# A change to a kernel

A Trainium2 kernel in raw Bass. Each change is traced through the code before it is run; then its result is given, and at the end why.

## The inputs

From the reference program:

~~~python
D_MODEL = 1024
BATCH = 1
SEQ = 256
DEPTH = 2
DEC_BATCH = 1
DEC_SEQ = 32
PAST_LEN = 256
CHUNK = 64
D_RNN = D_MODEL
RNN_BLOCKS = 16
RNN_BW = D_RNN // RNN_BLOCKS
CONV_W = 4
RG_C = 8.0
HEAD_DIM = 64
N_Q_HEADS = D_MODEL // HEAD_DIM
N_KV_HEADS = 2
GQA = N_Q_HEADS // N_KV_HEADS
WINDOW = 128
WIN_CHUNKS = WINDOW // CHUNK
ROPE_THETA = 10000.0
N_EXPERTS = 64
TOP_K = 8
N_GROUPS = 8
TOPK_GROUPS = 4
D_EXPERT = 256
D_SHARED = 256
ROUTED_SCALE = 2.5
MOE_BLOCK = 128
DN_ALPHA = (2 * DEPTH) ** 0.25
DN_BETA = (8 * DEPTH) ** -0.25
LN_EPS = 1e-5
Q_OFF = D_RNN
K_OFF = Q_OFF + N_Q_HEADS * HEAD_DIM
V_OFF = K_OFF + N_KV_HEADS * HEAD_DIM
GR_OFF = V_OFF + N_KV_HEADS * HEAD_DIM
GA_OFF = GR_OFF + D_MODEL
IN_COLS = GA_OFF + D_MODEL
kernel_name = 'hawk_swa_moe_streaming_step'
~~~

The reference program's inputs, by name, type and shape:

~~~text
x_prompt: float32 [1, 256, 1024]
x_sample: float32 [1, 32, 1024]
cache_k: float32 [2, 1, 128, 2, 64]
cache_v: float32 [2, 1, 128, 2, 64]
state_h: float32 [2, 1, 1024]
state_conv: float32 [2, 1, 3, 1024]
w_in: float32 [2, 1024, 4352]
conv_w: float32 [2, 4, 1024]
conv_b: float32 [2, 1024]
w_a: float32 [2, 16, 64, 64]
b_a: float32 [2, 1024]
w_x: float32 [2, 16, 64, 64]
b_x: float32 [2, 1024]
a_param: float32 [2, 1024]
sinks: float32 [2, 16]
w_br_rnn: float32 [2, 1024, 1024]
w_br_attn: float32 [2, 1024, 1024]
w_out: float32 [2, 1024, 1024]
ln1_g: float32 [2, 1024]
ln1_b: float32 [2, 1024]
w_router: float32 [2, 1024, 64]
e_bias: float32 [2, 64]
w1: float32 [2, 64, 1024, 256]
w3: float32 [2, 64, 1024, 256]
w2: float32 [2, 64, 256, 1024]
ws1: float32 [2, 1024, 256]
ws3: float32 [2, 1024, 256]
ws2: float32 [2, 256, 1024]
ln2_g: float32 [2, 1024]
ln2_b: float32 [2, 1024]
~~~

## The kernel

This version passes the check below. Parts that the changes do not touch are left out, as marked.

~~~python
from contextlib import ExitStack
import concourse.bass as bass
from concourse import mybir
F32 = mybir.dt.float32
F32R = mybir.dt.float32r
I32 = mybir.dt.int32
ALU = mybir.AluOpType
ACT = mybir.ActivationFunctionType
AX_X = mybir.AxisListType.X
P = 128
D = 1024
KC = D // P
TP, TS = 256, 32
T = TP + TS
TOK = [(0, 128), (128, 128), (256, 32)]
NT = len(TOK)
HD = 64
NQ = D // HD
NKV = 2
CONV_W = 4
RG_C = 8.0
NE, TOPK, NG, TOPG = 64, 8, 8, 4
EPG = NE // NG
DE = 256
ME = DE // P
ROUTED_SCALE = 2.5
SCALE = HD ** -0.5
# ... lines 28 to 30 left out
LN_EPS = 1e-5
# ... lines 32 to 35 left out
CAP = 64
QUAD = 4
# ... lines 38 to 41 left out
U = US + TS
V_CW, V_CB, V_BA, V_BX, V_AP, V_G1, V_B1, V_G2, V_B2, V_H0, V_CS = 0, 4, 5, 6, 7, 8, 9, 10, 11, 12, 13
# ... lines 44 to 50 left out
BIG = 1.0e30
MARK = -3.0e38
Z_RNN, Z_Q, Z_K, Z_V, Z_LRU, Z_GATE, Z_OUT, Z_FILL1, Z_SH2, Z_FILL2, Z_N = 0, 8, 16, 17, 18, 34, 50, 58, 66, 74, 82
Z_HALF = Z_N // 2
Z_FIRST = KC // 2
PIECES = ([("in", 256 * j) for j in range(4)] + [("q", j) for j in range(4)] + [("in", K_OFF)]
          + [("in", GR_OFF + 256 * j) for j in range(8)]
          + [(n, 256 * j) for j in range(4) for n in ("br_rnn", "br_attn")]
          + [("out", 256 * j) for j in range(4)] + [("router", 0), ("s1", 0), ("s3", 0), ("s2", 0)])
ND = len(PIECES)
D_IN, D_Q, D_KV, D_G, D_BR, D_OUT, D_ROUTER = 0, 4, 8, 9, 17, 25, 29
# ... lines 62 to 69 stand in the diff
def z_count(L, i):
    return Z_FIRST + L * Z_HALF + i // 2
def build(nc, inp, out, depth, alpha):
    with ExitStack() as ctx:
        def sb(name, shape, dt=F32, scope=ctx):
            return scope.enter_context(nc.sbuf_tensor(name, shape, dt))
        def sem(name):
            return ctx.enter_context(nc.semaphore(name))
        ps = ctx.enter_context(nc.psum_tensor("ps", [P, 8, 512], F32))
        cst = sb("cst", [P, NCONST])
        C = {k: cst[:, C_AT[k]:C_AT[k] + w] for k, w in CONSTS.items()}
        ident = C["ident"]
        experts = sb("experts", [P, QUAD, 3, KC * DE])
        dense = sb("dense", [P, RING, KC * 256])
        xT = sb("xT", [P, KC, T])
        prm_all = sb("prm_all", [P, depth, NV * KC])
        prm = sb("prm", [P, NV * KC])
        gperm_all = sb("gperm_all", [P, depth, 2, KC])
        gperm = sb("gperm", [P, 2, KC])
        ebias_all = sb("ebias_all", [P, depth, NE])
        ebias = sb("ebias", [P, NE])
        sink_all = sb("sink_all", [P, depth, NQ])
        kcT_all = sb("kcT_all", [P, depth, WIN])
        kcT = sb("kcT", [P, WIN])
        vc_all = sb("vc_all", [P, depth, NKV * HD])
# ... lines 95 to 99 left out
        mv = sb("mv", [P, NT, 2])
# ... lines 101 to 109 left out
        qT = sb("qT", [P, KC, T], scope=s1)
# ... lines 111 to 113 left out
        S = sb("S", [P, 2, 2, 3 * P], scope=s1)
# ... lines 115 to 117 left out
        tmp = sb("tmp", [P, 2, U], scope=s1)
        st = sb("st", [P, 8, KC], scope=s1)
        ats = sb("ats", [P, 2, 5, 4], scope=s1)
# ... lines 121 to 124 left out
        gr_s = B1f[:, 0:KC * T].rearrange("p (c t) -> p c t", c=KC)
        ga_s = B3f[:, 0:KC * T].rearrange("p (c t) -> p c t", c=KC)
        hT = B2f[:, 0:KC * T].rearrange("p (c t) -> p c t", c=KC)
        mT = B4f[:, 0:KC * T].rearrange("p (c t) -> p c t", c=KC)
        yP = hT
        u_, a_, gx_, gl_ = (f[:, 0:KC * U].rearrange("p (c t) -> p c t", c=KC) for f in (B2f, B2f, B3f, B4f))
        uF, aF, gxF, glF = (f[:, 0:KC * U] for f in (B2f, B2f, B3f, B4f))
# ... lines 132 to 161 left out
        gsl = sb("gsl", [P, 2], scope=s2)
        ffT = sb("ffT", [P, KC, T], scope=s2)
# ... lines 164 to 170 stand in the diff
        dense_in = [sem(f"dense_in{s}") for s in range(RING)]
        w13_in = [sem(f"w13_in{e}") for e in range(QUAD)]
# ... lines 173 to 175 left out
        z_ready = [sem(f"z_ready{b}") for b in range(2)]
        z_free = [sem(f"z_free{b}") for b in range(2)]
# ... lines 178 to 180 left out
        xc_used = sem("xc_used")
        own = sem("dve_own")
# ... lines 183 to 188 left out
        gxu = sem("gxu")
        a_and_t = sem("a_and_t")
        m2_ready = sem("m2_ready")
# ... lines 192 to 200 left out
        s_scores = sem("s_scores")
        s_masked = sem("s_masked")
        s_max = sem("s_max")
        s_exp = sem("s_exp")
        s_norm = sem("s_norm")
        sam_pT = sem("sam_pT")
        s_pT = sem("s_pT")
        s_pT_kept = sem("s_pT_kept")
# ... lines 209 to 214 stand in the diff
        tok_act = sem("tok_act")
        tok_dve = sem("tok_dve")
        y_rows = sem("y_rows")
        var_ready = sem("var_ready")
# ... lines 219 to 238 left out
        w2_done = sem("w2_done")
# ... lines 240 to 248 left out
        wait_carried = {e.engine: sem(f"wait_carried{i}") for i, e in enumerate((nc.sync, nc.gpsimd, nc.tensor, nc.scalar, nc.vector))}
# ... lines 250 to 253 left out
        def _(sp):
            sp.dma_start(cst[:, :], inp["consts"]).then_inc(consts_in, 16)
            xp = inp["x_prompt"].rearrange("b (t p) d -> p (b t) d", p=P)
            sp.dma_start(tok[:, 0:2, :], xp).then_inc(x_in, 16)
            sp.dma_start(tok[0:TS, 2, :], inp["x_sample"].rearrange("b t d -> (b t) d")).then_inc(x_in, 16)
            def wait_piece_used(L, d):
                kind, at = PIECES[d]
                j = {D_IN: d, D_Q: d - D_Q, D_G: d - D_G}
                if d < D_Q:
                    i = Z_RNN + 2 * d + 1
                elif d < D_KV:
                    i = Z_Q + 2 * (d - D_Q) + 1
                elif d == D_KV:
                    i = Z_V
# ... lines 268 to 274 stand in the diff
                elif kind == "router":
                    sp.wait_ge(logits, L + 1)
                    return
                else:
                    sp.wait_ge(sh_ready, L * 2 + (1 if kind == "s1" else 2))
                    return
                sp.wait_ge(z_ready[i % 2], z_count(L, i) + 1)
            def load_piece(L, d):
                kind, at = PIECES[d]
# ... lines 284 to 289 left out
                else:
                    sp.wait_ge(z_ready[1], Z_FIRST + L * Z_HALF - (Z_N - Z_SH2 - KC) // 2)
# ... lines 292 to 301 left out
                elif kind == "router":
                    dst = slot[:, 0:KC * NE].rearrange("p (k c) -> p k c", k=KC)
                    sp.dma_start(dst, rows(inp["w_router"])).then_inc(s, 16)
                elif kind == "s2":
                    dst = slot.rearrange("p (m c) -> p m c", m=ME)
                    sp.dma_start(dst, rows(inp["ws2"])).then_inc(s, 16)
                else:
                    w = {"in": "w_in", "br_rnn": "w_br_rnn", "out": "w_out", "s1": "ws1", "s3": "ws3"}[kind]
                    sp.dma_start(full, rows(inp[w])[:, :, at:at + 256]).then_inc(s, 16)
            def load_w13(L, i, u):
                for e in (2 * u, 2 * u + 1):
                    at = L * NE + i * QUAD + e
                    for j, w in enumerate(("w1", "w3")):
                        src = inp[w].rearrange("l e (p k) c -> (l e) p (k c)", k=KC)[bass.ds(at, 1)]
                        sp.dma_start(experts[:, e, j, :], src.rearrange("o p x -> p (o x)")).then_inc(w13_in[e], 16)
            def load_w2(L, i, u):
                for e in (2 * u, 2 * u + 1):
                    at = L * NE + i * QUAD + e
                    src = inp["w2"].rearrange("l e (m p) c -> (l e) p m c", p=P)[bass.ds(at, 1)]
                    dst = experts[:, e, 2, :].rearrange("p (m c) -> p m c", m=ME)
                    sp.dma_start(dst, src.rearrange("o p m c -> p (o m) c")).then_inc(w2_in[e], 16)
            done = sp.alloc_register("quads_done")
            sp.reg_mov(done, 0)
            with sp.Fori(0, depth) as L:
# ... lines 326 to 337 stand in the diff
                with sp.Fori(1, nr * NQUAD) as t:
                    for u in range(2):
                        sp.wait_ge(w13_done, FREE + (q0 + t) * 2 + (u - 1))
                        load_w13(L, t % NQUAD, u)
                        sp.wait_ge(w2_done, FREE + (q0 + t) * 4 + (2 * u - 2))
                        load_w2(L, t % NQUAD, u)
# ... lines 344 to 349 stand in the diff
                carry_wait(pool)
                nc.gpsimd.memset(wax[:, :, :, :], 0.0).then_inc(wax_zero, 1)
                pool.wait_ge(wax_zero, L + 1)
                carry_wait(pool)
                for j, w in enumerate(("w_x", "w_a")):
                    src = inp[w][bass.ds(L, 1)].rearrange("l (c g) i o -> g i (l c) o", g=2)
                    for g in range(2):
                        pool.dma_start(wax[g * HD:g * HD + HD, j, :, g * HD:g * HD + HD], src[g]).then_inc(wax_in, 16)
                pool.wait_ge(z_free[Z_V % 2], z_count(L, Z_V) + 1)
# ... lines 359 to 361 left out
                pool.dma_start(rows(out["v_sample"]), v[0:TS, 2, :]).then_inc(kv_stored, 16)
# ... lines 363 to 365 left out
                pool.dma_start(rows(out["k_sample"]), k_rows[0:TS, 1, :]).then_inc(kv_stored, 16)
# ... lines 367 to 382 left out
        def _(pe):
            mm, transpose = nc.tensor.matmul, nc.tensor.transpose
            def bank_of(L, i):
                pe.wait_ge(z_free[i % 2], z_count(L, i))
                return ps[:, i % 2, :]
            def over_features(bank, d, col, rhs, n):
                w = dense[:, d % RING, :].rearrange("p (k c) -> p k c", k=KC)
                for k in range(KC):
                    last = mm(bank[:, 0:n], w[:, k, col:col + P], rhs(k), start=k == 0, stop=k == KC - 1)
                return last
            def piece(L, d):
                pe.wait_ge(dense_in[d % RING], piece_landed(L, d))
            def fill_xT(wait):
                for c in range(KC):
                    wait(c)
                    for t, (at, n) in enumerate(TOK):
                        last = transpose(ps[:, c % 2, at:at + n], tok[0:n, t, c * P:c * P + P], ident[0:n, 0:n])
                    last.then_inc(z_ready[c % 2], 1)
            def to_tokens(src):
                for t, (at, n) in enumerate(TOK):
                    for h in range(2):
                        for c in range(4):
                            last = transpose(ps[0:n, 2 + 2 * t + h, c * P:c * P + P], src[:, 4 * h + c, at:at + n], ident)
                        last.then_inc(tok_ps, 1)
# ... lines 407 to 420 stand in the diff
                xk = lambda k: xT[:, k, :]
                for b in range(2):
                    pe.wait_ge(z_free[b], Z_FIRST + L * Z_HALF)
                for m in range(KC):
                    if m % 2 == 0:
                        piece(L, D_IN + m // 2)
                    over_features(bank_of(L, Z_RNN + m), D_IN + m // 2, m % 2 * P, xk, T).then_inc(z_ready[m % 2], 1)
                for c in range(KC):
# ... lines 429 to 431 left out
                    bank = bank_of(L, Z_Q + c)
                    over_features(bank, d, c % 2 * P, xk, T).then_inc(z_ready[c % 2], 1)
                piece(L, D_KV)
                over_features(bank_of(L, Z_K), D_KV, 0, xk, T).then_inc(z_ready[Z_K % 2], 1)
                bank = bank_of(L, Z_V)
                w = dense[:, D_KV % RING, :].rearrange("p (k c) -> p k c", k=KC)
                for t, (at, n) in enumerate(TOK):
                    for k in range(KC):
                        last = mm(bank[0:n, t * P:t * P + P], xT[:, k, at:at + n], w[:, k, P:2 * P], start=k == 0, stop=k == KC - 1)
                last.then_inc(z_ready[Z_V % 2], 1)
                pe.wait_ge(wax_in, (L + 1) * 64)
                for c in range(KC):
                    pe.wait_ge(u_ready, L * KC + c + 1)
# ... lines 445 to 450 stand in the diff
                for h in range(2):
                    lo, hi = h * HD, h * HD + HD
                    for a in range(2):
                        for i in range(4):
                            q = qT[lo:hi, 4 * a + i, TP:T]
                            o = ps[32 * i:32 * i + 32, 2 + h, a * 160:a * 160 + 160]
# ... lines 457 to 462 stand in the diff
                        p = S[:, 0, h, a * 160:a * 160 + 160]
# ... lines 464 to 469 stand in the diff
                    lo, hi = h * HD, h * HD + HD
                    pt = PTa[:, 0, :, :].rearrange("p h x -> p (h x)")[:, h * 256:h * 256 + 256]
                    ptn = PTa[:, 1, :, :].rearrange("p h x -> p (h x)")[:, h * 256:h * 256 + 256]
                    for a in range(2):
                        o = ps[lo:hi, 6, a * P:a * P + P]
# ... lines 475 to 484 stand in the diff
                        lo, hi = h * HD, h * HD + HD
# ... lines 486 to 502 stand in the diff
                        lo, hi = h * HD, h * HD + HD
                        pt = PTa[:, c % 2, h, :]
                        mm(ps[lo:hi, 6, P:2 * P], v[:, 0, lo:hi], pt[:, 0:P], start=True, stop=False)
# ... lines 506 to 526 stand in the diff
                        piece(L, D_OUT + m // 2)
                    over_features(bank_of(L, Z_OUT + m), D_OUT + m // 2, m % 2 * P, lambda k: mT[:, k, :], T)\
                        .then_inc(z_ready[m % 2], 1)
                for b in range(2):
                    pe.wait_ge(z_free[b], z_count(L, Z_OUT + KC))
                pe.wait_ge(out_kept, 2 * L + 2)
                to_tokens(yP)
# ... lines 534 to 537 left out
                for b in range(2):
                    pe.wait_ge(z_free[b], z_count(L, Z_FILL1 + KC))
# ... lines 540 to 657 left out
                pe.wait_ge(c_added, FREE + pe.snap(done) * KC)
# ... lines 659 to 661 left out
                fill_xT(lambda c: bank_of(L, Z_FILL2 + c))
            for b in range(2):
                pe.wait_ge(z_free[b], Z_FIRST + depth * Z_HALF)
            to_tokens(xT)
        @block.scalar
# ... lines 667 to 688 stand in the diff
            for c in range(0, KC, 2):
                act.wait_ge(z_ready[0], c // 2 + 1)
                activation(xT[:, c, :], ps[:, 0, 0:T], ACT.Copy).then_inc(z_free[0], 1)
            def norm_rows(L, k):
                for t, (at, n) in enumerate(TOK):
                    act.wait_ge(var_ready, (2 * L + k) * NT + (t + 1))
                    activation(mv[0:n, t, 1:2], mv[0:n, t, 1:2], ACT.Sqrt).then_inc(dev_ready, 1)
                for t, (at, n) in enumerate(TOK):
                    act.wait_ge(norm_set, (2 * L + k) * NT + (t + 1))
                    activation(tok[0:n, t, 512:D], ps[0:n, 3 + 2 * t, :], ACT.Identity, bias=mv[0:n, t, 0:1],
                               scale=mv[0:n, t, 1:2]).then_inc(tok_act, 1)
            def norm_back(L, g, b, first):
                for c in range(0, KC, 2):
                    bank = z_item(L, first + c)
                    activation(xT[:, c, :], bank[:, 0:T], ACT.Identity, bias=prm[:, b * KC + c:b * KC + c + 1],
                               scale=prm[:, g * KC + c:g * KC + c + 1]).then_inc(z_free[0], 1)
            done = act.alloc_register("quads_done")
            act.reg_mov(done, 0)
            with act.Fori(0, depth) as L:
                act.wait_ge(neg_abs, L + 1)
                activation(small[:, 0:KC], small[:, 0:KC], ACT.Exp).then_inc(exp_abs, 1)
                act.wait_ge(rows_kept, 2)
                for m in range(KC):
                    bank = z_item(L, Z_RNN + m)
                    activation(B1[:, m, CONV_W - 1:CONV_W - 1 + TP], bank[:, 0:TP], ACT.Copy)
                    activation(B1[:, m, XC - TS:XC], bank[:, TP:T], ACT.Copy).then_inc(z_free[m % 2], 1)
                bank = z_item(L, Z_V)
                activation(v[:, 0:2, :], bank[:, 0:2 * P].rearrange("p (t c) -> p t c", t=2), ACT.Copy)
                activation(v[0:TS, 2, :], bank[0:TS, 2 * P:3 * P], ACT.Copy).then_inc(z_free[Z_V % 2], 1)
                act.wait_ge(layer_prm, L + 1)
                for c in range(KC):
                    for j, (dst, b) in enumerate(((gx_, V_BX), (gl_, V_BA))):
# ... lines 721 to 726 stand in the diff
                    activation(a_[:, c, :], gl_[:, c, :], ACT.Exp, scale=c8[:, 0, c:c + 1]).then_inc(act_own, 1)
# ... lines 728 to 740 stand in the diff
                for h in range(2):
# ... lines 742 to 768 stand in the diff
                    activation(PTa[:, w, 1, :], ps[:, 5, 0:3 * P], ACT.Copy).then_inc(s_pT_kept, 1)
                norm_rows(L, 0)
                for t, (at, n) in enumerate(TOK):
# ... lines 772 to 779 left out
                activation(score[0:TS, 2, :], ps[0:TS, 2, 2 * NE:3 * NE], ACT.Sigmoid).then_inc(score_ready, 1)
# ... lines 781 to 784 left out
                def keep_gathered(n, js=range(4)):
                    act.wait_ge(w13_done, FREE + n * 2)
                    for j in js:
                        act.wait_ge(xg_full, n * 4 + (j + 1))
                        for k in (2 * j, 2 * j + 1):
                            last = activation(xg[:, k, :], ps[:, j % 2, k % 2 * 256:k % 2 * 256 + 256], ACT.Identity,
                                              bias=gperm[:, 1, k:k + 1], scale=gperm[:, 0, k:k + 1])
# ... lines 792 to 833 left out
            for t, (at, n) in enumerate(TOK):
                act.wait_ge(tok_ps, (2 * depth + 0) * 2 * NT + 2 * t + 2)
                activation(tok[0:n, t, 512:D], ps[0:n, 3 + 2 * t, :], ACT.Copy).then_inc(y_rows, 1)
        @block.vector
        def _(dve):
# ... lines 839 to 841 left out
            def link(ins, plain=False):
                steps[0] += 1
                ins.then_inc(own, 1)
                dve.wait_ge(own, before[0] + steps[0])
                if plain:
                    carry_wait(dve)
            def z_item(L, i):
                dve.wait_ge(z_ready[i % 2], z_count(L, i) + 1)
# ... lines 850 to 863 stand in the diff
                        dve.wait_ge(tok_ps, (2 * L + k) * 2 * NT + (2 * t + h + 1))
                        V.bn_stats(stat[0:n, t, h, :], ps[0:n, 2 + 2 * t + h, :]).then_inc(stat_own, 1)
                    dve.wait_ge(stat_own, base + (3 * t + 2))
# ... lines 867 to 873 stand in the diff
                    dve.wait_ge(stat_own, base + (3 * NT + t + 1))
                    V.scalar_tensor_tensor(mv[0:n, t, 0:1], mv[0:n, t, 0:1], -1.0, mv[0:n, t, 1:2], ALU.mult, ALU.mult)\
                        .then_inc(norm_set, 1)
                    dve.wait_ge(norm_set, (2 * L + k) * NT + (t + 1))
                    V.tensor_scalar(tok[0:n, t, 0:512], ps[0:n, 2 + 2 * t, :], mv[0:n, t, 1:2], mv[0:n, t, 0:1],
                                    ALU.mult, ALU.add).then_inc(tok_dve, 1)
            def norm_back(L, g, b, first):
                for c in range(1, KC, 2):
                    bank = z_item(L, first + c)
                    V.tensor_scalar(xT[:, c, :], bank[:, 0:T], prm[:, g * KC + c:g * KC + c + 1],
                                    prm[:, b * KC + c:b * KC + c + 1], ALU.mult, ALU.add).then_inc(z_free[1], 1)
            done = dve.alloc_register("quads_done")
            dve.reg_mov(done, 0)
            with dve.Fori(0, depth) as L:
# ... lines 888 to 894 stand in the diff
                V.tensor_copy(kcT[:, :], kcT_all[:, bass.ds(L, 1), :].rearrange("p o c -> p (o c)"))
                V.tensor_copy(vc[:, :], vc_all[:, bass.ds(L, 1), :].rearrange("p o c -> p (o c)"))
                sk = sink_all[:, bass.ds(L, 1), :].rearrange("p o (h c) -> p (o c) h", h=2)
# ... lines 898 to 935 left out
                V.tensor_copy(st[:, 5:8, :], B1[:, :, XC - 3:XC].rearrange("p c j -> p j c")).then_inc(xc_used, 1)
                rot = tmp[:, :, :].rearrange("p a t -> p (a t)")[:, 0:T]
                for c in range(KC + 1):
                    i = Z_Q + c
                    dst = qT[:, c, :] if c < KC else kT[:, :]
                    bank = z_item(L, i)
                    V.tensor_tensor(dst, bank[:, 0:T], C["cos"], ALU.mult)
                    for x in range(4):
                        a, b = 32 * x, 32 * (x ^ 1)
                        last = V.tensor_tensor(rot[a:a + 32, :], bank[b:b + 32, 0:T], C["sin"][b:b + 32, :], ALU.mult)
                    last.then_inc(z_free[i % 2], 1)
# ... lines 947 to 955 stand in the diff
                def soften(w, sinks, n):
                    m, nm, dif = ats[:, w, 0, :], ats[:, w, 1, :], ats[:, w, 3, :]
                    link(V.scalar_tensor_tensor(m, m, SCALE, sinks, ALU.mult, ALU.max))
                    link(V.tensor_scalar(nm, m, -1.0, None, ALU.mult))
                    V.tensor_tensor(dif, sinks, nm, ALU.add).then_inc(s_max, 1)
                def normalise(w, parts, n):
                    dve.wait_ge(s_exp, n)
                    den, rd = ats[:, w, 2, :], ats[:, w, 0, :]
                    link(V.tensor_tensor(den, den, ats[:, w, 4, :], ALU.add))
                    link(V.reciprocal(rd, den))
                    for x, s in enumerate(parts):
                        last = V.tensor_scalar(s, s, rd[:, x:x + 1], None, ALU.mult)
                    last.then_inc(s_norm, 1)
                n = L * (KC + 1) + 1
                dve.wait_ge(s_scores, n)
                for h in range(2):
                    last = V.tensor_reduce(ats[:, 0, 0, 2 * h:2 * h + 2], ps[:, 2 + h, 0:320].rearrange("p (a s) -> p a s", a=2),
# ... lines 973 to 987 stand in the diff
                V.memset(a_[:, :, US - 1:US], 0.0)
                link(V.tensor_tensor(gxF, gxF, glF, ALU.mult))
                h0 = prm[:, V_H0 * KC:V_H0 * KC + KC].rearrange("p (c o) -> p c o", o=1)
                link(V.tensor_copy(gx_[:, :, US - 1:US], h0))
                V.tensor_tensor_scan(glF, aF, gxF, 0.0, ALU.mult, ALU.add).then_inc(h_scan, 1)
# ... lines 993 to 1002 stand in the diff
                    last.then_inc(s_masked, 1)
                    dve.wait_ge(s_masked, L * KC + c + 1)
# ... lines 1005 to 1030 stand in the diff
                    low = xl[:, t, :] if t < NT - 1 else xh[TS:2 * TS, t, :]
                    V.tensor_tensor(low.rearrange("p (k f) -> p f k", k=KC),
# ... lines 1033 to 1035 left out
                norm_back(L, V_G1, V_B1, Z_FILL1)
# ... lines 1037 to 1139 left out
                with dve.Fori(0, nr) as r:
# ... lines 1141 to 1145 left out
                    quad(q + (NQUAD - 1), NQUAD - 1, last=True)
                    add_output(q + (NQUAD - 1))
# ... lines 1148 to 1154 stand in the diff
                dve.wait_ge(tok_ps, 2 * depth * 2 * NT + 2 * t + 1)
                V.tensor_copy(tok[0:n, t, 0:512], ps[0:n, 2 + 2 * t, :]).then_inc(y_rows, 1)
def _constants():
# ... lines 1158 to 1166 left out
    wide = np.where((kw <= q + 2) & (kw >= q), 0.0, -BIG)
# ... lines 1168 to 1182 left out
def kernel(**inputs):
# ... lines 1184 to 1188 left out
    depth = arrays["w_in"].shape[0]
    nc = bacc.Bacc("TRN2", target_bir_lowering=False, num_devices=1)
    inp = {k: nc.dram_tensor("in_" + k, a.shape, mybir.dt.from_np(a.dtype), kind="ExternalInput").ap() for k, a in arrays.items()}
# ... lines 1192 to 1199 left out
~~~

## The check

Each version is built for the chip and then run in the instruction-level simulator with its race detector on. The run must end, and the outputs must be finite and agree with the reference within bounds. A version can fail by a data race, a semaphore race, a deadlock, NaN or inf, wrong values, a read of memory that it has not written, or a refusal by the build. The simulator fills memory that was never written with NaN and refuses most reads of bytes that still belong to an earlier tile. The race detector takes semaphore waits and drains, with what follows from them, as order. Queue order serves between TensorE's matmuls and transposes, except in the row-tile case below; on another engine it does not order a compute instruction's write after an earlier compute instruction's read, whatever the distance. It also counts as data races, when nothing orders them, two engines on one PSUM bank and 32-partition quadrant, reads included; two matmuls from different row tiles of one tiling mode into one bank and quadrant; and two Pool instructions in which different Q7 cores both read or both write the same 16 partitions, the cores being counted from each operand's start partition. A wait on an engine's compute instruction covers its earlier compute instructions. Most reads of SBUF or PSUM bytes last written under another tensor's name are refused, padding included.

## Change 1, to the kernel above

~~~diff
--- before.py
+++ after.py
@@ -62,8 +62,12 @@
 RING = 3
 DMAS = {"q": 4, "br_attn": 2}
 SLOT_INC = [sum(16 * DMAS.get(PIECES[d][0], 1) for d in range(s, ND, RING)) for s in range(RING)]
-PARAM_DMAS = 2 * 17
-CH = 145
+VECTOR_DMAS, CACHED_DMAS = 11, 6
+EXPERTS_AFTER = (D_KV + 1, D_G + 1, D_G + 3, D_G + 4)
+GATES_AHEAD = ((0, 1), (2, 3), (4,))
+GATES_WITH = ((5,), (6, 7), (8,), (9, 10), (11,), (12, 13), (14,), (15,))
+H_WITH = 2
+CH = 133
 FREE = 1
 def piece_landed(L, d):
     return L * SLOT_INC[d % RING] + sum(16 * DMAS.get(PIECES[x][0], 1) for x in range(d % RING, d + 1, RING))
@@ -164,7 +168,8 @@
         s2.close()
         raw = B1f[:, 0:2 * depth * P].rearrange("p (k l c) -> p k l c", k=2, l=depth)
         consts_in = sem("consts_in")
-        params_in = sem("params_in")
+        vectors_in = sem("vectors_in")
+        cached_in = sem("cached_in")
         x_in = sem("x_in")
         rows_ready = sem("rows_ready")
         rows_kept = sem("rows_kept")
@@ -209,6 +214,7 @@
         s_o = sem("s_o")
         o_ready = sem("o_ready")
         gates_ready = sem("gates_ready")
+        br_rnn_ready = sem("br_rnn_ready")
         br_ready = sem("br_ready")
         br_used = sem("br_used")
         tok_ps = sem("tok_ps")
@@ -268,7 +274,7 @@
                 elif d < D_BR:
                     i = Z_GATE + 2 * (d - D_G) + 1
                 elif d < D_OUT:
-                    sp.wait_ge(br_ready, L * KC + 2 * ((d - D_BR) // 2) + 2)
+                    sp.wait_ge(br_rnn_ready if kind == "br_rnn" else br_ready, L * KC + 2 * ((d - D_BR) // 2) + 2)
                     return
                 elif d < D_ROUTER:
                     i = Z_OUT + 2 * (d - D_OUT) + 1
@@ -326,12 +332,13 @@
                 for d in range(RING):
                     load_piece(L, d)
                 q0 = sp.snap(done)
-                sp.wait_ge(w2_done, FREE + q0 * 4)
-                for u in range(2):
-                    load_w13(L, 0, u)
-                    load_w2(L, 0, u)
                 for d in range(RING, ND):
                     load_piece(L, d)
+                    if d == EXPERTS_AFTER[0]:
+                        sp.wait_ge(w2_done, FREE + q0 * 4)
+                    if d in EXPERTS_AFTER:
+                        u, part = divmod(EXPERTS_AFTER.index(d), 2)
+                        (load_w2 if part else load_w13)(L, 0, u)
                 sp.wait_ge(rounds_set, L + 1)
                 carry_wait(sp)
                 nr = sp.value_load(rounds[0:1, 0:1], min_val=1, max_val=MAX_ROUNDS)
@@ -344,6 +351,13 @@
                 sp.reg_add(done, done, nr * NQUAD)
         @block.gpsimd
         def _(pool):
+            pool.dma_start(raw[:, 1, :, :], inp["cache_k"].rearrange("l b t g d -> (b t) l (g d)")).then_inc(cached_in, 16)
+            pool.dma_start(vc_all[:, :, :], inp["cache_v"].rearrange("l b t g d -> (b t) l (g d)")).then_inc(cached_in, 16)
+            for j, name in enumerate(("ln1_g", "ln1_b")):
+                pool.dma_start(gperm_all[:, :, j, :], inp[name].rearrange("l (p k) -> p l k", k=KC)).then_inc(cached_in, 16)
+            wide = lambda w: w.rearrange("(o l) n -> o l n", o=1).to_broadcast((P, depth, w.shape[1]))
+            pool.dma_start(ebias_all[:, :, :], wide(inp["e_bias"])).then_inc(cached_in, 16)
+            pool.dma_start(sink_all[:, :, :], wide(inp["sinks"])).then_inc(cached_in, 16)
             with pool.Fori(0, depth) as L:
                 for b in range(2):
                     pool.wait_ge(z_free[b], Z_FIRST + L * Z_HALF)
@@ -407,14 +421,14 @@
             for s in (w13_done, w2_done, c_full, ohT_full, hid_turned):
                 pe.sem_inc(s, FREE)
             pe.wait_ge(consts_in, 16)
-            pe.wait_ge(params_in, PARAM_DMAS * 16)
+            pe.wait_ge(x_in, 32)
+            fill_xT(lambda c: pe.wait_ge(z_free[c % 2], c // 2) if c >= 2 else None)
+            pe.wait_ge(vectors_in, VECTOR_DMAS * 16)
+            pe.wait_ge(cached_in, CACHED_DMAS * 16)
             for l in range(depth):
                 transpose(ps[:, 2, l * P:l * P + P], raw[:, 0, l, :], ident)
                 last = transpose(ps[:, 3, l * P:l * P + P], raw[:, 1, l, :], ident)
             last.then_inc(rows_ready, 1)
-            pe.wait_ge(x_in, 32)
-            fill_xT(lambda c: pe.wait_ge(z_free[c % 2], c // 2) if c >= 2 else None)
-            pe.wait_ge(rows_kept, 2)
             done = pe.alloc_register("quads_done")
             pe.reg_mov(done, 0)
             with pe.Fori(0, depth) as L:
@@ -445,6 +459,12 @@
                     for j in range(2):
                         bank = bank_of(L, Z_LRU + 2 * c + j)
                         mm(bank[:, 0:U], wax[:, j, c, :], u_[:, c, :], start=True, stop=True).then_inc(z_ready[j], 1)
+                def gate_chunks(ms):
+                    for m in ms:
+                        d = D_G + m // 2
+                        if m % 2 == 0:
+                            piece(L, d)
+                        over_features(bank_of(L, Z_GATE + m), d, m % 2 * P, xk, T).then_inc(z_ready[m % 2], 1)
                 pe.wait_ge(q_ready, L * (KC + 1) + KC + 1)
                 transpose(ps[:, 7, 0:P], kT[:, TP - WIN:TP], ident)
                 transpose(ps[0:TS, 7, P:2 * P], kT[:, TP:T], ident).then_inc(out_rows, 1)
@@ -457,6 +477,7 @@
                             mm(o[:, 0:WIN], q, kcT[lo:hi, :], start=True, stop=True)
                             last = mm(o[:, WIN:WIN + TS], q, kT[lo:hi, TP:T], start=True, stop=True)
                 last.then_inc(s_scores, 1)
+                gate_chunks(GATES_AHEAD[0])
                 pe.wait_ge(s_norm, L * (KC + 1) + 1)
                 for h in range(2):
                     for a in range(2):
@@ -464,6 +485,7 @@
                         transpose(ps[:, 4 + h, a * P:a * P + P], p[:, 0:WIN], ident)
                         last = transpose(ps[0:TS, 4 + h, (2 + a) * P:(3 + a) * P], p[:, WIN:WIN + TS], ident)
                 last.then_inc(s_pT, 1)
+                gate_chunks(GATES_AHEAD[1])
                 pe.wait_ge(z_free[Z_V % 2], z_count(L, Z_V) + 1)
                 pe.wait_ge(s_pT_kept, L * (KC + 1) + 1)
                 for h in range(2):
@@ -475,10 +497,10 @@
                         mm(o, vc[:, lo:hi], pt[:, a * P:a * P + P], start=True, stop=False)
                         last = mm(o, v[0:TS, 2, lo:hi], ptn[0:TS, a * P:a * P + P], start=False, stop=True)
                 last.then_inc(s_o, 1)
-                for c in range(KC):
-                    n = L * (KC + 1) + c + 1
+                gate_chunks(GATES_AHEAD[2])
+                def pair_scores(c):
                     if c == 0:
-                        pe.wait_ge(s_exp, n)
+                        pe.wait_ge(s_exp, L * (KC + 1) + 1)
                     else:
                         pe.wait_ge(s_masked, L * KC + c)
                     for h in range(2):
@@ -486,17 +508,8 @@
                         mm(ps[:, 2 + h, 0:TP], qT[lo:hi, c, P:TP], kT[lo:hi, 0:TP], start=True, stop=True)
                         last = mm(ps[:, 2 + h, TP:TP + P], qT[lo:hi, c, 0:P], kT[lo:hi, 0:P], start=True, stop=True)
                     last.then_inc(s_scores, 1)
-                    for m in (2 * c, 2 * c + 1):
-                        d = D_G + m // 2
-                        if m % 2 == 0:
-                            piece(L, d)
-                        over_features(bank_of(L, Z_GATE + m), d, m % 2 * P, xk, T).then_inc(z_ready[m % 2], 1)
-                    pe.wait_ge(s_norm, n + 1)
-                    pe.wait_ge(s_pT_kept, n)
-                    for h in range(2):
-                        for k in range(3):
-                            last = transpose(ps[:, 4 + h, k * P:k * P + P], S[:, c % 2, h, k * P:k * P + P], ident)
-                    last.then_inc(s_pT, 1)
+                def pair_output(c):
+                    n = L * (KC + 1) + c + 1
                     pe.wait_ge(s_pT_kept, n + 1)
                     pe.wait_ge(o_ready, n)
                     for h in range(2):
@@ -506,21 +519,35 @@
                         mm(ps[lo:hi, 6, P:2 * P], v[:, 1, lo:hi], pt[:, P:2 * P], start=False, stop=True)
                         last = mm(ps[lo:hi, 6, 0:P], v[:, 0, lo:hi], pt[:, 2 * P:3 * P], start=True, stop=True)
                     last.then_inc(s_o, 1)
+                pair_scores(0)
+                for c in range(KC):
+                    n = L * (KC + 1) + c + 1
+                    if c < KC - 1:
+                        pair_scores(c + 1)
+                    gate_chunks(GATES_WITH[c])
+                    pe.wait_ge(s_norm, n + 1)
+                    pe.wait_ge(s_pT_kept, n)
+                    for h in range(2):
+                        for k in range(3):
+                            last = transpose(ps[:, 4 + h, k * P:k * P + P], S[:, c % 2, h, k * P:k * P + P], ident)
+                    last.then_inc(s_pT, 1)
+                    if c > 0:
+                        pair_output(c - 1)
+                pair_output(KC - 1)
                 pe.wait_ge(st_ready, L + 1)
                 pe.wait_ge(out_kept, 2 * L + 1)
                 carry_wait(pe)
                 transpose(ps[0:8 * KC, 7, 0:P], st[:, :, :].rearrange("p v c -> p (v c)"), ident).then_inc(out_rows, 1)
                 pe.wait_ge(h_ready, L + 1)
                 pe.wait_ge(o_ready, (L + 1) * (KC + 1))
-                for m in range(KC):
-                    d = D_BR + m // 2 * 2
-                    if m % 2 == 0:
+                for j in range(KC // 2):
+                    for i, (src, sig) in enumerate(((hT, br_rnn_ready), (qT, br_ready))):
+                        d = D_BR + 2 * j + i
                         piece(L, d)
-                        piece(L, d + 1)
-                    if m >= 2:
-                        pe.wait_ge(br_used, L * KC + m - 1)
-                    over_features(ps[:, 2 + m % 2, :], d, m % 2 * P, lambda k: hT[:, k, :], T)
-                    over_features(ps[:, 4 + m % 2, :], d + 1, m % 2 * P, lambda k: qT[:, k, :], T).then_inc(br_ready, 1)
+                        for m in (2 * j, 2 * j + 1):
+                            if m >= 2 and i == 0:
+                                pe.wait_ge(br_used, L * KC + m - 1)
+                            over_features(ps[:, 2 + 2 * i + m % 2, :], d, m % 2 * P, lambda k: src[:, k, :], T).then_inc(sig, 1)
                 pe.wait_ge(br_used, (L + 1) * KC)
                 for m in range(KC):
                     if m % 2 == 0:
@@ -667,22 +694,14 @@
         def _(act):
             activation = nc.scalar.activation
             act.sem_inc(hidT_ready, FREE)
-            def rows_of(w, at, n, l):
-                act.dma_start(raw[at * KC:(at + n) * KC, 0, l, :], w).then_inc(params_in, 16)
-            for l in range(depth):
-                rows_of(inp["conv_w"][l].rearrange("j (c p) -> (j c) p", p=P), V_CW, CONV_W, l)
-                for at, name in ((V_CB, "conv_b"), (V_BA, "b_a"), (V_BX, "b_x"), (V_AP, "a_param"), (V_G1, "ln1_g"),
-                                 (V_B1, "ln1_b"), (V_G2, "ln2_g"), (V_B2, "ln2_b")):
-                    rows_of(inp[name][l].rearrange("(c p) -> c p", p=P), at, 1, l)
-                rows_of(inp["state_h"][l].rearrange("b (c p) -> (b c) p", p=P), V_H0, 1, l)
-                rows_of(inp["state_conv"][l].rearrange("b j (c p) -> (b j c) p", p=P), V_CS, CONV_W - 1, l)
-                act.dma_start(raw[:, 1, l, :], inp["cache_k"][l].rearrange("b t g d -> (b t) (g d)")).then_inc(params_in, 16)
-                act.dma_start(vc_all[:, l, :], inp["cache_v"][l].rearrange("b t g d -> (b t) (g d)")).then_inc(params_in, 16)
-                for j, name in enumerate(("ln1_g", "ln1_b")):
-                    act.dma_start(gperm_all[:, l, j, :], inp[name][l].rearrange("(p k) -> p k", k=KC)).then_inc(params_in, 16)
-                wide = lambda w: w[l].rearrange("(o n) -> o n", o=1).to_broadcast((P, w.shape[1]))
-                act.dma_start(ebias_all[:, l, :], wide(inp["e_bias"])).then_inc(params_in, 16)
-                act.dma_start(sink_all[:, l, :], wide(inp["sinks"])).then_inc(params_in, 16)
+            def rows_of(w, at, n):
+                act.dma_start(raw[at * KC:(at + n) * KC, 0, :, :], w).then_inc(vectors_in, 16)
+            rows_of(inp["conv_w"].rearrange("l j (c p) -> (j c) l p", p=P), V_CW, CONV_W)
+            for at, name in ((V_CB, "conv_b"), (V_BA, "b_a"), (V_BX, "b_x"), (V_AP, "a_param"), (V_G1, "ln1_g"),
+                             (V_B1, "ln1_b"), (V_G2, "ln2_g"), (V_B2, "ln2_b")):
+                rows_of(inp[name].rearrange("l (c p) -> c l p", p=P), at, 1)
+            rows_of(inp["state_h"].rearrange("l b (c p) -> (b c) l p", p=P), V_H0, 1)
+            rows_of(inp["state_conv"].rearrange("l b j (c p) -> (b j c) l p", p=P), V_CS, CONV_W - 1)
             def z_item(L, i):
                 act.wait_ge(z_ready[i % 2], z_count(L, i) + 1)
                 return ps[:, i % 2, :]
@@ -721,6 +740,13 @@
                         bank = z_item(L, Z_LRU + 2 * c + j)
                         activation(dst[:, c, :], bank[:, 0:U], ACT.Sigmoid, bias=prm[:, b * KC + c:b * KC + c + 1])\
                             .then_inc(z_free[j], 1)
+                act.wait_ge(s_max, L * (KC + 1) + 1)
+                for h in range(2):
+                    for a in range(2):
+                        x = 2 * h + a
+                        activation(S[:, 0, h, a * 160:a * 160 + 160], ps[:, 2 + h, a * 160:a * 160 + 160], ACT.Exp,
+                                   bias=ats[:, 0, 1, x:x + 1], scale=SCALE, accum_out=ats[:, 0, 2, x:x + 1])
+                activation(ats[:, 0, 4, :], ats[:, 0, 3, :], ACT.Exp).then_inc(s_exp, 1)
                 act.wait_ge(gxu, L + 1)
                 act.wait_ge(z_free[1], z_count(L, Z_LRU + 2 * KC))
                 for c in range(KC):
@@ -728,13 +754,13 @@
                 act.wait_ge(act_own, (L + 1) * KC)
                 for c in range(KC):
                     activation(gl_[:, c, :], gl_[:, c, :], ACT.Tanh, scale=c8[:, 1, c:c + 1]).then_inc(a_and_t, 1)
-                act.wait_ge(s_max, L * (KC + 1) + 1)
-                for h in range(2):
-                    for a in range(2):
-                        x = 2 * h + a
-                        activation(S[:, 0, h, a * 160:a * 160 + 160], ps[:, 2 + h, a * 160:a * 160 + 160], ACT.Exp,
-                                   bias=ats[:, 0, 1, x:x + 1], scale=SCALE, accum_out=ats[:, 0, 2, x:x + 1])
-                activation(ats[:, 0, 4, :], ats[:, 0, 3, :], ACT.Exp).then_inc(s_exp, 1)
+                def keep_gates(ms):
+                    for m in ms:
+                        bank = z_item(L, Z_GATE + m)
+                        dst = gr_s[:, m, :] if m < KC else ga_s[:, m - KC, :]
+                        activation(dst, bank[:, 0:T], ACT.Tanh, scale=0.5).then_inc(z_free[m % 2], 1)
+                act.wait_ge(xc_used, L + 1)
+                keep_gates(GATES_AHEAD[0])
                 act.wait_ge(s_pT, L * (KC + 1) + 1)
                 ptc = PTa[:, 0, :, :].rearrange("p h x -> p (h x)")
                 ptn = PTa[0:TS, 1, :, :].rearrange("p h x -> p (h x)")
@@ -742,27 +768,30 @@
                     activation(ptc[:, h * 256:h * 256 + 256], ps[:, 4 + h, 0:256], ACT.Copy)
                     last = activation(ptn[:, h * 256:h * 256 + 256], ps[0:TS, 4 + h, 256:512], ACT.Copy)
                 last.then_inc(s_pT_kept, 1)
-                act.wait_ge(m2_ready, (L + 1) * KC)
+                keep_gates(GATES_AHEAD[1])
+                act.wait_ge(m2_ready, (L + 1) * (KC // 2))
                 activation(glF, glF, ACT.Sqrt).then_inc(mult_ready, 1)
-                act.wait_ge(xc_used, L + 1)
-                for c in range(KC):
-                    n = L * (KC + 1) + c + 1
+                keep_gates(GATES_AHEAD[2])
+                def exponentials(c):
                     w = c % 2
-                    act.wait_ge(s_max, n + 1)
+                    act.wait_ge(s_max, L * (KC + 1) + c + 2)
                     for b, (lo, hi) in enumerate(((0, TP), (TP, TP + P))):
                         for h in range(2):
                             x = 2 * b + h
                             activation(S[:, w, h, lo:hi], S[:, w, h, lo:hi], ACT.Exp, bias=ats[:, w, 1, x:x + 1],
                                        scale=SCALE, accum_out=ats[:, w, 2, x:x + 1])
                     activation(ats[:, w, 4, :], ats[:, w, 3, :], ACT.Exp).then_inc(s_exp, 1)
-                    if c == KC // 2:
+                exponentials(0)
+                for c in range(KC):
+                    n = L * (KC + 1) + c + 1
+                    w = c % 2
+                    if c == H_WITH:
                         act.wait_ge(h_scan, L + 1)
                         activation(hT[:, :, 0:TP], gl_[:, :, 0:TP], ACT.Copy)
                         activation(hT[:, :, TP:T], gl_[:, :, US:U], ACT.Copy).then_inc(h_ready, 1)
-                    for m in (2 * c, 2 * c + 1):
-                        bank = z_item(L, Z_GATE + m)
-                        dst = gr_s[:, m, :] if m < KC else ga_s[:, m - KC, :]
-                        activation(dst, bank[:, 0:T], ACT.Sigmoid).then_inc(z_free[m % 2], 1)
+                    if c < KC - 1:
+                        exponentials(c + 1)
+                    keep_gates(GATES_WITH[c])
                     act.wait_ge(s_pT, n + 1)
                     act.wait_ge(s_o, L * (KC + 1) + max(c, 1))
                     activation(PTa[:, w, 0, :], ps[:, 4, 0:3 * P], ACT.Copy)
@@ -850,14 +879,14 @@
                 return ps[:, i % 2, :]
             for s in (hid_ready, yl_ready, ohT_ready, c_added):
                 dve.sem_inc(s, FREE)
+            for c in range(1, KC, 2):
+                dve.wait_ge(z_ready[1], c // 2 + 1)
+                V.tensor_copy(xT[:, c, :], ps[:, 1, 0:T]).then_inc(z_free[1], 1)
             dve.wait_ge(rows_ready, 1)
             V.tensor_copy(prm_all[:, :, :], ps[:, 2, 0:depth * P].rearrange("p (l c) -> p l c", l=depth)).then_inc(rows_kept, 1)
             V.tensor_copy(kcT_all[:, :, :], ps[:, 3, 0:depth * P].rearrange("p (l c) -> p l c", l=depth)).then_inc(rows_kept, 1)
             dve.wait_ge(rows_kept, 2)
-            for c in range(1, KC, 2):
-                dve.wait_ge(z_ready[1], c // 2 + 1)
-                V.tensor_copy(xT[:, c, :], ps[:, 1, 0:T]).then_inc(z_free[1], 1)
-            def stats(L, k):
+            def stats(L, k, eps):
                 base = (2 * L + k) * 4 * NT
                 for t, (at, n) in enumerate(TOK):
                     for h in range(2):
@@ -867,7 +896,7 @@
                     carry_wait(dve)
                     V.bn_aggr(mv[0:n, t, :], stat[0:n, t, :, :]).then_inc(stat_own, 1)
                     dve.wait_ge(stat_own, base + (3 * t + 3))
-                    V.tensor_scalar(mv[0:n, t, 1:2], mv[0:n, t, 1:2], LN_EPS, None, ALU.add).then_inc(var_ready, 1)
+                    V.tensor_scalar(mv[0:n, t, 1:2], mv[0:n, t, 1:2], eps, None, ALU.add).then_inc(var_ready, 1)
                 for t, (at, n) in enumerate(TOK):
                     dve.wait_ge(dev_ready, (2 * L + k) * NT + (t + 1))
                     V.reciprocal(mv[0:n, t, 1:2], mv[0:n, t, 1:2]).then_inc(stat_own, 1)
@@ -888,7 +917,7 @@
                 before[0] = L * CH
                 for b in range(2):
                     dve.wait_ge(z_free[b], Z_FIRST + L * Z_HALF)
-                dve.wait_ge(params_in, PARAM_DMAS * 16)
+                dve.wait_ge(cached_in, CACHED_DMAS * 16)
                 V.tensor_copy(prm[:, :], prm_all[:, bass.ds(L, 1), :].rearrange("p o c -> p (o c)"))
                 V.tensor_copy(gperm[:, :, :], gperm_all[:, bass.ds(L, 1), :, :].rearrange("p o j k -> p (o j) k"))
                 V.tensor_copy(ebias[:, :], ebias_all[:, bass.ds(L, 1), :].rearrange("p o c -> p (o c)"))
@@ -947,9 +976,6 @@
                     dve.wait_ge(z_free[i % 2], z_count(L, i) + 1)
                     V.tensor_tensor(dst, dst, rot, ALU.add).then_inc(q_ready, 1)
                     dve.wait_ge(q_ready, L * (KC + 1) + c + 1)
-                for b in range(2):
-                    dve.wait_ge(z_free[b], z_count(L, Z_LRU + 2 * KC))
-                V.tensor_tensor(gxF, gxF, uF, ALU.mult).then_inc(gxu, 1)
                 dve.wait_ge(out_rows, 2 * L + 1)
                 V.tensor_copy(k_rows[:, 0, :], ps[:, 7, 0:P])
                 V.tensor_copy(k_rows[0:TS, 1, :], ps[0:TS, 7, P:2 * P]).then_inc(out_kept, 1)
@@ -973,15 +999,16 @@
                                            AX_X, ALU.max)
                 link(last)
                 soften(0, sinkS[:, :, :].rearrange("p h a -> p (h a)"), n)
+                for b in range(2):
+                    dve.wait_ge(z_free[b], z_count(L, Z_LRU + 2 * KC))
+                V.tensor_tensor(gxF, gxF, uF, ALU.mult).then_inc(gxu, 1)
                 normalise(0, [S[:, 0, h, a * 160:a * 160 + 160] for h in range(2) for a in range(2)], n)
-                for c in range(KC):
-                    dve.wait_ge(a_and_t, L * KC + c + 1)
-                    t_ = tmp[:, c % 2, :]
-                    link(V.tensor_scalar(t_, gl_[:, c, :], 1.0, None, ALU.add))
-                    link(V.reciprocal(t_, t_))
-                    V.scalar_tensor_tensor(gl_[:, c, :], gl_[:, c, :], 2.0, t_, ALU.mult, ALU.mult).then_inc(m2_ready, 1)
-                dve.wait_ge(s_o, n)
-                V.tensor_copy(qT[:, :, TP:T], ps[:, 6, 0:KC * TS].rearrange("p (c t) -> p c t", c=KC)).then_inc(o_ready, 1)
+                for c in range(0, KC, 2):
+                    dve.wait_ge(a_and_t, L * KC + c + 2)
+                    link(V.tensor_tensor(tmp[:, :, :], a_[:, c:c + 2, :], a_[:, c:c + 2, :], ALU.mult))
+                    V.scalar_tensor_tensor(gl_[:, c:c + 2, :], tmp[:, :, :], 1.0, gl_[:, c:c + 2, :], ALU.add, ALU.mult)\
+                        .then_inc(m2_ready, 1)
+                    dve.wait_ge(m2_ready, L * (KC // 2) + c // 2 + 1)
                 dve.wait_ge(mult_ready, L + 1)
                 link(V.memset(gl_[:, :, 0:1], 1.0))
                 V.memset(a_[:, :, 0:1], 0.0)
@@ -993,10 +1020,9 @@
                 dve.wait_ge(h_scan, L + 1)
                 V.tensor_copy(st[:, 0, :], gl_[:, :, TP - 1])
                 V.tensor_copy(st[:, 1, :], gl_[:, :, U - 1]).then_inc(st_ready, 1)
-                for c in range(KC):
-                    n = L * (KC + 1) + c + 1
+                def mask_and_max(c):
                     w = c % 2
-                    dve.wait_ge(s_scores, n + 1)
+                    dve.wait_ge(s_scores, L * (KC + 1) + c + 2)
                     dve.wait_ge(s_pT, L * (KC + 1) + max(c, 1))
                     for h in range(2):
                         last = V.tensor_tensor(S[:, w, h, :], ps[:, 2 + h, 0:3 * P], C["mask"], ALU.add)
@@ -1005,26 +1031,37 @@
                     V.tensor_reduce(ats[:, w, 0, 0:2], S[:, w, :, 0:TP], AX_X, ALU.max)
                     link(V.tensor_reduce(ats[:, w, 0, 2:4], S[:, w, :, TP:TP + P], AX_X, ALU.max))
                     soften(w, sinkP[:, c, :, :].rearrange("p b h -> p (b h)"), n)
-                    if c > 0:
-                        dve.wait_ge(s_o, n)
-                        V.tensor_copy(qT[:, c - 1, 0:TP], ps[:, 6, 0:TP]).then_inc(o_ready, 1)
-                    normalise(w, [S[:, w, h, lo:hi] for lo, hi in ((0, TP), (TP, TP + P)) for h in range(2)], n + 1)
-                dve.wait_ge(s_o, n + 1)
-                V.tensor_copy(qT[:, KC - 1, 0:TP], ps[:, 6, 0:TP]).then_inc(o_ready, 1)
+                def keep_output(c):
+                    dve.wait_ge(s_o, L * (KC + 1) + c + 2)
+                    V.tensor_copy(qT[:, c, 0:TP], ps[:, 6, 0:TP]).then_inc(o_ready, 1)
+                mask_and_max(0)
+                dve.wait_ge(s_o, L * (KC + 1) + 1)
+                V.tensor_copy(qT[:, :, TP:T], ps[:, 6, 0:KC * TS].rearrange("p (c t) -> p c t", c=KC)).then_inc(o_ready, 1)
+                for c in range(KC):
+                    w = c % 2
+                    if c < KC - 1:
+                        mask_and_max(c + 1)
+                    if c > 1:
+                        keep_output(c - 2)
+                    normalise(w, [S[:, w, h, lo:hi] for lo, hi in ((0, TP), (TP, TP + P)) for h in range(2)],
+                              L * (KC + 1) + c + 2)
+                keep_output(KC - 2)
+                keep_output(KC - 1)
                 dve.wait_ge(out_rows, 2 * L + 2)
                 V.tensor_copy(st_rows[0:8 * KC, :], ps[0:8 * KC, 7, 0:P]).then_inc(out_kept, 1)
                 dve.wait_ge(z_free[0], z_count(L, Z_OUT))
                 dve.wait_ge(z_free[1], z_count(L, Z_OUT))
                 for m in range(KC):
+                    dve.wait_ge(br_rnn_ready, L * KC + m + 1)
+                    V.scalar_tensor_tensor(gr_s[:, m, :], gr_s[:, m, :], 1.0, ps[:, 2 + m % 2, 0:T], ALU.add, ALU.mult)
                     dve.wait_ge(br_ready, L * KC + m + 1)
-                    V.tensor_tensor(gr_s[:, m, :], ps[:, 2 + m % 2, 0:T], gr_s[:, m, :], ALU.mult)
-                    link(V.tensor_tensor(ga_s[:, m, :], ps[:, 4 + m % 2, 0:T], ga_s[:, m, :], ALU.mult))
+                    link(V.scalar_tensor_tensor(ga_s[:, m, :], ga_s[:, m, :], 1.0, ps[:, 4 + m % 2, 0:T], ALU.add, ALU.mult))
                     V.tensor_tensor(mT[:, m, :], gr_s[:, m, :], ga_s[:, m, :], ALU.add).then_inc(br_used, 1)
                 for m in range(KC):
                     bank = z_item(L, Z_OUT + m)
-                    V.scalar_tensor_tensor(yP[:, m, :], xT[:, m, :], alpha, bank[:, 0:T], ALU.mult, ALU.add)\
+                    V.scalar_tensor_tensor(yP[:, m, :], xT[:, m, :], 2.0 * alpha, bank[:, 0:T], ALU.mult, ALU.add)\
                         .then_inc(z_free[m % 2], 1)
-                stats(L, 0)
+                stats(L, 0, 4.0 * LN_EPS)
                 V.memset(score[:, 2, :], 0.0).then_inc(score_clear, 1)
                 for t, (at, n) in enumerate(TOK):
                     dve.wait_ge(xh_ready, L * NT + t + 1)
@@ -1148,7 +1185,7 @@
                     V.tensor_scalar(iota[:, :], iota[:, :], float(CAP), None, ALU.add).then_inc(next_round, NQUAD)
                     dve.wait_ge(next_round, q + NQUAD)
                     dve.reg_add(done, done, NQUAD)
-                stats(L, 1)
+                stats(L, 1, LN_EPS)
                 norm_back(L, V_G2, V_B2, Z_FILL2)
             assert steps[0] == CH, steps[0]
             for t, (at, n) in enumerate(TOK):
~~~

### Trace

1. The hunks in order.
- Constants: `VECTOR_DMAS, CACHED_DMAS = 11, 6`, gate and expert schedules, `CH` 145 to 133.
- Semaphores: `params_in` splits into `vectors_in` and `cached_in`; `br_rnn_ready` is new.
- SP: branch pieces wait on two semaphores; first expert loads move between dense pieces.
- Pool: six start DMAs into `raw`, `vc_all`, `gperm_all`, `ebias_all`, `sink_all`.
- PE start: `fill_xT` goes first; `rows_kept` wait removed.
- PE layer: gates in chunks (banks 0, 1), scores one pair ahead (2, 3), outputs one pair late (6), branch products signalled separately (2 to 5).
- ACT: merged vector DMAs, earlier decode exponentials, Tanh gates, pipelined `exponentials`.
- DVE: `xT` copies first, new `1-a^2` formula, `gxu` later, pipelined softmax, doubled `mT`, `eps` argument.

2. Start DMAs. Vectors: `conv_w`, eight names, `state_h`, `state_conv` = 11, target 176. Pool: K, V, two `gperm`, `e_bias`, `sinks` = 6, target 96. Waits are for full totals, so completion order is irrelevant. For `conv_w`, `(j c)` has strides 1024 and 128 with c of 8, hence mergeable; `raw` rows run 0 to 8*16 = 128, all written. K arrives as [128, depth, 128], matching `raw[:, 1, :, :]`. Broadcasts are [P, depth, width] on both sides.

3. Does dropping PE's `rows_kept` wait expose banks 2 and 3? PE next writes them in the decode scores, after `q_ready` reaches L*9+9. DVE raises that only after its own `dve.wait_ge(rows_kept, 2)`. ACT's overwrite of B1, where `raw` lives, keeps `act.wait_ge(rows_kept, 2)`. DVE now serves odd `xT` banks before waiting for `rows_ready`, matching PE's order, so no cycle forms.

4. SP. `EXPERTS_AFTER` = (9, 10, 12, 13): `divmod` gives w13 u0, w2 u0, w13 u1, w2 u1. The `w2_done` wait comes at d=9, before any of them. Each buffer is loaded once. Ring loads still wait for the piece three earlier.

5. `CH`. The old m2 loop had 2 links for 8 trips = 16; the new one has 1 for 4 trips = 4. 145-12 = 133. `mask_and_max` has three links for eight calls and `normalise` two for nine calls, as before; the branch loop keeps one per m.

6. Formula. With a = exp(-y), t = tanh(y), (1+a^2)t = 1-a^2, equal to the old 2t/(1+t). DVE waits `a_and_t` for c+2; all of `a_` is done before any tanh through `act_own`. `tmp` is rewritten next trip: the read at c is closed by `m2_ready` L*4+c/2+1. The old rot reads ended at the waited `q_ready`. ACT waits for (L+1)*4.

7. Gate algebra. sigmoid(x) = (1+tanh(x/2))/2, so `mT` and the output product double; `2.0 * alpha` doubles the residual and variance rises fourfold, matched by `4.0 * LN_EPS`. The normalised rows are unchanged. The second norm keeps `LN_EPS`. Each new `scalar_tensor_tensor` has one PSUM input, within the one-PSUM-tensor rule that the Trainium skill's PSUM page gives for VectorE.

8. Decode part, layer 0. ACT frees all LRU banks, waits `s_max` 1, exponentiates, and raises `s_exp` 1. DVE raises `s_max` before waiting for LRU frees, then `gxu`, then `s_exp`. No cycle. PE puts gates 0, 1 in freed banks; ACT keeps them after tanh and `xc_used`. PE waits `s_norm` 1, transposes, issues gates 2, 3; ACT keeps the transposes before gates 2, 3. PE then issues the output and gate 4; ACT waits `m2_ready`, runs Sqrt, keeps gate 4. All consistent.

9. Do early gates overwrite live data? `gr_s` shares B1, whose last conv use is fenced by `xc_used`. `ga_s` shares B3 with `gx_`; its first write is m=8, in `GATES_WITH[2]`. At c=2, `act.wait_ge(h_scan, L + 1)` precedes `keep_gates`, so the scan is over. `hT` over `a_` has the same fence. The lists cover 0 to 15 once; odd-only chunks 5 and 15 use the piece already waited for at 4 and 14.

10. Pair pipeline, L=0. `pair_scores(0)` waits `s_exp` 1: bank 2, 3 readers are done. `mask_and_max(0)` waits `s_scores` 2 and `s_pT` 1; `s_masked` 1 admits `pair_scores(1)`. In trip 0 DVE masks pair 1 (`s_scores` 3), ACT exponentiates pair 1 (`s_max` 3), PE issues gate 5 and waits `s_norm` 2. DVE normalises pair 0 on `s_exp` 2, raised ahead of the loop. PE then raises `s_pT` 2 and ACT `s_pT_kept` 2.

11. Trip 2. PE scores pair 3 after `s_masked` 3, issues gate 8, waits `s_norm` 4, transposes, then `pair_output(1)` waits `s_pT_kept` 3 and `o_ready` 2. DVE masks pair 3 on `s_scores` 5 and `s_pT` 3, copies output 0 on `s_o` 2 (from PE trip 1), giving `o_ready` 2. ACT writes `PTa[:, 0]` after `s_o` 2, the end of output 0. Nothing waits on a later trip.

12. Last trip. DVE copies output 5 on `s_o` 7, giving `o_ready` 7, and normalises 7. PE runs output 6 on `o_ready` 7; DVE copies it on `s_o` 8, giving 8; output 7 runs on 8 and its copy waits for 9. Total `o_ready` is 9, as PE demands before branches.

13. Could same-engine reuse race in `S` or `ats`? Mask of pair c+1 overwrites slot (c-1)%2. Its `s_pT` target L*9+c+1 is the transpose of pair c-1, itself behind that pair's `s_norm`, which covers the reads of `rd`. ACT's reads of `nm` and `dif` are behind the `s_exp` waited in `normalise(c-1)`. Pair 0 uses the decode transpose; pair 1 uses the slot from the previous layer, whose last transpose is count L*9.

14. PSUM. Bank 6: each output waits for the preceding copy's `o_ready`. Banks 4, 5: `s_pT_kept` n precedes new transposes. Scores of head h always use the same row group and bank 2+h, so no row-tile clash is added. `qT[:, c, 0:TP]` is overwritten after `s_o` of pair c, behind its scores.

15. Branches. For j=1, m=2 waits `br_used` 1 and m=3 waits 2; both are met before the i=1 products reuse banks 4, 5. `br_used` follows the `link` covering both PSUM reads. SP releases piece 17+2j on `br_rnn_ready` and 18+2j on `br_ready`, each at 2j+2. DVE waits for all gates freed before reading `gr_s`.

16. Weighing: no fault was found. The riskiest new access is gate 8's write over `gx_`, closed by `act.wait_ge(h_scan, L + 1)` at c == `H_WITH`. Next is reuse of `S`, closed by the `s_pT` wait. The remaining doubt lies in unprinted aliases and conv lines. The forecast is that the version passes.

Verdict before the run: it passes the check (chance of passing: 87 in 100).

### Result

The version passed the check.

## Why change 1 passed

A near version failed with a data race:

~~~text
RaceCondition: Single-core race (core 0)
WRITE(tmp) without proper synchronization with prior op READ(tmp) which is DVE instruction #149, but this WRITE is only synchronized with DVE instructions through #148.
Prior Instruction I-3728 : DVE TensorScalarPtr wait:S[dve_own]>=R[DVE_tmp_3725] out=[dt.float32@B4_set:[[2352, 128], [1, 582]]] in=[dt.float32@tmp_set:[[582, 128], [1, 582]], 1, dt.float32@B4_set:[[2352, 128], [1, 582]]] op0=AluOpType.add reverse0=False op1=AluOpType.mult reverse1=False apply_transpose=False is_tensor_scalar_addr=False is_scalar_tensor_tensor=True is_tensor_tensor_scan=False negate_second_output=False  update:S[m2_ready]++1
[cut]
~~~

From that version to this one:

~~~diff
--- before.py
+++ after.py
@@ -1009,4 +1009,5 @@
                     V.scalar_tensor_tensor(gl_[:, c:c + 2, :], tmp[:, :, :], 1.0, gl_[:, c:c + 2, :], ALU.add, ALU.mult)\
                         .then_inc(m2_ready, 1)
+                    dve.wait_ge(m2_ready, L * (KC // 2) + c // 2 + 1)
                 dve.wait_ge(mult_ready, L + 1)
                 link(V.memset(gl_[:, :, 0:1], 1.0))
~~~

The riskiest place is the new pair loop on the Vector engine. Every trip squares `a_` into the whole of `tmp[:, :, :]`. The `scalar_tensor_tensor` then reads `tmp` and raises `m2_ready`, and the next trip writes `tmp` again.

The `link` covers only the square. The added `dve.wait_ge(m2_ready, L * (KC // 2) + c // 2 + 1)` covers the read: in layer 0 it waits for 1, 2, 3 and 4.

Without that line, the near version failed with `WRITE(tmp)` against `READ(tmp)` by DVE instruction #149, with synchronization only through #148. The printed reader, I-3728, updates `m2_ready`, so it is this `scalar_tensor_tensor`. The cut message does not print the writer; it is likely the next trip's square.

The old loop used `tmp[:, c % 2, :]`. A slot was rewritten two trips later, after the next trip's `link` waits, which also cover the earlier read.

The deciding rule is the check's: outside TensorE, queue order does not put a compute instruction's write after an earlier compute instruction's read, and a wait on an engine's compute instruction covers its earlier compute instructions. The data hazards that the VectorE page measures between two instructions with no semaphore are read-after-write only, so the effect of the missing wait on a chip is not run.

The trace in hindsight. The forecast was right. Step 6 decided it: "the read at c is closed by `m2_ready` L*4+c/2+1" is exactly the wait the near version lacked, and `KC // 2` is 4. Step 16 ranked gate 8 and the reuse of `S` as riskiest and did not name `tmp`, though step 6 had closed it. Step 9's list of odd-only chunks is incomplete: `GATES_WITH` also has `(11,)`, whose piece is waited for at 10. Step 4's ring waits rest partly on left-out parts of `load_piece`. Step 6's meaning of a and t rests on the left-out filling of `c8`. Step 9's B1 fence rests partly on left-out conv lines. The pass settles these for the check only.

To carry over. When a Vector-engine loop changes from alternating halves of a scratch buffer to rewriting all of it each trip, check that a wait covers the last read of one trip before the next trip's first write.
